# A change to a kernel

A Trainium2 kernel in Tile for eight cores. Each change is traced through the code before it is run; then its result is given, and at the end why.

## The inputs

From the reference program:

~~~python
D_MODEL = 2048
BATCH = 1
SEQ = 256
DEPTH = 2
MLSTM_WIDTH = D_MODEL
MLSTM_HEADS = 4
MLSTM_HEAD_DIM = MLSTM_WIDTH // MLSTM_HEADS
CHUNK = 128
QK_CONV = 5
FGATE_BIAS_LO = 3.0
FGATE_BIAS_HI = 6.0
CONV_WIDTH = D_MODEL
CONV_KERNEL = 31
EPS = 1e-6
_SIZES = (MLSTM_WIDTH,) * 5 + (4 * MLSTM_HEADS,) + (CONV_WIDTH,) * 3 + (D_MODEL,) * 2
N_IN = int(sum(_SIZES))
_OFFSETS = tuple(int(o) for o in np.cumsum(_SIZES)[:-1])
GATE_OFFSET = 5 * MLSTM_WIDTH
kernel_name = "bidir_mlstm_conformer_conv_gated_hybrid"
_drawn_inputs = setup_float32
def setup_float32(seed: int = 0) -> dict:
    key = jax.random.key(0)
    ks = jax.random.split(key, 16)
    f32 = jnp.float32
    L, D, H = DEPTH, D_MODEL, MLSTM_HEADS
    nrm = lambda k, shape, scale: scale * jax.random.normal(k, shape, f32)
    x = nrm(ks[0], (BATCH, SEQ, D), 1.0)
    norm_w = 1.0 + nrm(ks[1], (L, D), 0.02)
    w_in = nrm(ks[2], (L, D, N_IN), D ** -0.5)
    b_in = nrm(ks[3], (L, N_IN), 0.02)
    f_bias = jnp.linspace(FGATE_BIAS_LO, FGATE_BIAS_HI, H, dtype=f32)
    b_in = b_in.at[:, GATE_OFFSET + H:GATE_OFFSET + 2 * H].add(f_bias)
    b_in = b_in.at[:, GATE_OFFSET + 3 * H:GATE_OFFSET + 4 * H].add(f_bias)
    qk_conv_w = nrm(ks[4], (L, QK_CONV, 2 * MLSTM_WIDTH), QK_CONV ** -0.5)
    mlstm_norm_w = 1.0 + nrm(ks[5], (L, MLSTM_WIDTH), 0.02)
    w_a = nrm(ks[6], (L, MLSTM_WIDTH, D), MLSTM_WIDTH ** -0.5)
    dw_w = nrm(ks[7], (L, CONV_KERNEL, CONV_WIDTH), CONV_KERNEL ** -0.5)
    dw_b = nrm(ks[8], (L, CONV_WIDTH), 0.02)
    ln_w = 1.0 + nrm(ks[9], (L, CONV_WIDTH), 0.02)
    ln_b = nrm(ks[10], (L, CONV_WIDTH), 0.02)
    w_b = nrm(ks[11], (L, CONV_WIDTH, D), CONV_WIDTH ** -0.5)
    w_out = nrm(ks[12], (L, D, D), D ** -0.5)
    final_norm_w = 1.0 + nrm(ks[13], (D,), 0.02)
    return {"x": x, "norm_w": norm_w, "w_in": w_in, "b_in": b_in,
            "qk_conv_w": qk_conv_w, "mlstm_norm_w": mlstm_norm_w, "w_a": w_a,
            "dw_w": dw_w, "dw_b": dw_b, "ln_w": ln_w, "ln_b": ln_b, "w_b": w_b,
            "w_out": w_out, "final_norm_w": final_norm_w}
def setup_float32(seed=0):
    import zlib
    import numpy as np
    out = dict(_drawn_inputs(seed))
    spreads = {}
    factors = {'norm_w': 3.038,
     'mlstm_norm_w': 6.278,
     'dw_b': 5.337,
     'ln_w': 8.0,
     'ln_b': 8.0,
     'final_norm_w': 2.778}
    for name, (base, spread) in spreads.items():
        noise = np.random.default_rng([zlib.crc32(name.encode()), seed]).standard_normal(out[name].shape)
        drawn = base * np.exp(spread * noise) if base else spread * noise
        out[name] = __import__('jax').numpy.asarray(drawn.astype(out[name].dtype))
    for name, factor in factors.items():
        out[name] = (out[name] * factor).astype(out[name].dtype)
    return out
def setup_inputs():
    return {k: jnp.asarray(v).astype(jnp.bfloat16) for k, v in setup_float32(0).items()}
~~~

## The kernel

This version passes the check below. Parts that the changes do not touch are left out, as marked.

~~~python
import concourse.bass as bass
from concourse import mybir
from concourse.libnrt import (
    PhysicalAddress,
    get_dma_mask_from_physical,
    logical_to_physical_core_id,
)
BF = mybir.dt.bfloat16
F32 = mybir.dt.float32
AF = mybir.ActivationFunctionType
OP = mybir.AluOpType
AX = mybir.AxisListType
POOL = mybir.EngineType.Pool
L, S, D, KT = 2, 256, 2048, 16
HD = 512
EPS = 1e-6
GATE = 5 * D
NW = 6
PT, HT = 20, 10
ORDER_ONLY = mybir.DependencyInfo(mybir.DependencyClass.NoSync, mybir.DependencyReason.DATA)
SYNC = mybir.DependencyInfo(mybir.DependencyClass.Sync, mybir.DependencyReason.DATA)
N8 = ("core_a", "core_b", "hbm")
GROUPS = [list(range(8))]
R_NW, R_B, R_QK, R_MW, R_DW, R_DB, R_LW, R_LB, R_FW = 0, 2, 22, 42, 44, 106, 108, 110, 112
NROW = 114
Q, K, V, O, ZA, GA_, GB_, ZB, MGA, MGB = range(10)
def sec_off(s):
    return s * D if s < 5 else 5 * D + 16 + (s - 5) * D
def input_shard_spec():
    return {
        "w_a": (None, None, N8), "w_b": (None, None, N8), "w_out": (None, None, N8),
        "mlstm_norm_w": (None, N8), "dw_w": (None, None, N8), "dw_b": (None, N8),
        "ln_w": (None, N8), "ln_b": (None, N8), "final_norm_w": (N8,),
    }
def kernel(tc, ins, outs):
    nc = tc.nc
    out = outs[0][0]
    act, vec, pe, pool = nc.scalar, nc.vector, nc.tensor, nc.gpsimd
    from contextlib import ExitStack
    with ExitStack() as st:
        cp = st.enter_context(tc.sbuf_pool(name="c", bufs=1))
        wp = st.enter_context(tc.sbuf_pool(name="w", bufs=1))
        gp = st.enter_context(tc.sbuf_pool(name="g", bufs=1))
        sp = st.enter_context(tc.sbuf_pool(name="s", bufs=1))
        pacc = st.enter_context(tc.psum_pool(name="pacc", bufs=5))
        psm = st.enter_context(tc.psum_pool(name="psm", bufs=3))
        FR = mybir.dt.float32r
        warm = cp.tile([128, 1], F32, name="warm")
        vec.memset(warm[:], 0.0)
        act.activation(warm[:], warm[:], AF.Tanh)
        onesb = cp.tile([128, 128], BF, name="onesb")
        vec.memset(onesb[:], 1.0)
        ident = cp.tile([128, 128], BF, name="ident")
        pool.affine_select(out=ident[:], in_=onesb[:], pattern=[[-1, 128]], compare_op=OP.is_equal, fill=0.0, base=0, channel_multiplier=1)
        x = ins["x"][0]
        xt = [[sp.tile([128, D // 2], BF, name=f"xt{h}{t}") for t in range(2)] for h in range(2)]
        def load_x(h):
            for t, eng in ((0, nc.sync), (1, nc.sync if h else nc.scalar)):
                eng.dma_start(out=xt[h][t][:], in_=x[t * 128:(t + 1) * 128, h * (D // 2):(h + 1) * (D // 2)])
        load_x(0)
        nw0r = cp.tile([16, 128], BF, name="nw0r")
        nc.scalar.dma_start(out=nw0r[:], in_=ins["norm_w"][0].rearrange("(r c) -> r c", c=128))
        xo = cp.tile([128, 2, 256], BF, name="xo")
        prow = [cp.tile([NROW, 128], BF, name=f"prow{l}") for l in range(L)]
        vbr = [cp.tile([1, 272], BF, name=f"vbr{l}") for l in range(L)]
# ... lines 66 to 91 left out
        ORDER = (GB_, GA_, Q, V, K, O, ZB, ZA, MGB, MGA, "w_b", "w_a", "w_out")
        W = [{}, {}]
        LOADS = [(l, s, h) for l in range(L) for s in ORDER for h in range(2)]
        li = [0]
        def load_half(l, s, h, after=None):
            if s not in W[l]:
                W[l][s] = wp.tile([128, KT, 272], BF, name="w", bufs=NW)
# ... lines 99 to 107 left out
            if after is not None:
                for d in ld:
                    tc.add_manual_dep(d.ins, after.ins.name, SYNC, reason="load order")
        def load_w(after=None, halves=2):
            for _ in range(halves):
                if li[0] >= len(LOADS):
                    return
                load_half(*LOADS[li[0]], after)
                li[0] += 1
# ... lines 117 to 122 left out
        for _ in range(4):
            load_w()
        load_params(1, nc.sync, nc.sync, nc.sync, lambda: pid_s, nc.sync, lambda: pid_s)
        fwr = cp.tile([1, 256], BF, name="fwr")
        nc.sync.dma_start(out=fwr[:], in_=ins["final_norm_w"].rearrange("(o c) -> o c", o=1))
        identf = cp.tile([128, 128], F32, name="identf")
        up = cp.tile([128, 128], F32, name="up")
        lo = cp.tile([128, 128], F32, name="lo")
        onesf = cp.tile([128, 128], F32, name="onesf")
        onesr = cp.tile([128, 128], FR, name="onesr")
        mask = cp.tile([128, 2, 2, 256], BF, name="mask")
        mhalf = cp.tile([128, 2], F32, name="mhalf")
        eps8 = cp.tile([128, 8], F32, name="eps8")
        vec.memset(eps8[:], EPS / 8)
        lgz = cp.tile([128, 4], F32, name="lgz")
        vec.memset(lgz[:], 0.0)
        vec.memset(mhalf[:], -0.5)
        vec.memset(onesf[:], 1.0)
        vec.tensor_copy(onesr[:], onesf[:])
        vec.tensor_copy(identf[:], ident[:])
        def late_constants():
            vec.memset(mask[:], 0.0)
            pool.affine_select(out=up[:], in_=onesf[:], pattern=[[1, 128]], compare_op=OP.is_ge, fill=0.0, base=0, channel_multiplier=-1)
            pool.affine_select(out=lo[:], in_=onesf[:], pattern=[[-1, 128]], compare_op=OP.is_ge, fill=0.0, base=0, channel_multiplier=1)
            for t in range(2):
                pool.affine_select(out=mask[:, 0, t, :], in_=mask[:, 0, t, :], pattern=[[-1, 256]], compare_op=OP.is_ge, fill=-1e30, base=128 * t, channel_multiplier=1)
                pool.affine_select(out=mask[:, 1, t, :], in_=mask[:, 1, t, :], pattern=[[1, 256]], compare_op=OP.is_ge, fill=-1e30, base=-128 * t, channel_multiplier=-1)
        def pairbuf(name):
            return [gp.tile([128, 8, 256], BF, name=f"{name}{j}") for j in range(2)]
        gxs = [gp.tile([128, 8, 2], F32, name=f"gxs{l}") for l in range(L)]
        gcs = [gp.tile([128, 8, 4], F32, name=f"gcs{l}") for l in range(L)]
        psx = [gp.tile([128, 2, 256], BF, name=f"psx{l}") for l in range(L)]
        hsx = [gp.tile([128, 2], F32, name=f"hsx{l}") for l in range(L)]
        gya, gc, gm = pairbuf("gya"), pairbuf("gc"), pairbuf("gm")
        gxj = [pairbuf("gx"), gya]
        shared = [t[:] for t in gxj[0] + gxs + gcs + psx + hsx + gya + gc + gm]
        par, parh, parq, vbb, dgc = [], [], [], [], []
        def make_params(l):
            pt = psm.tile([128, NROW], BF, name="small")
            pe.transpose(pt[:], prow[l][:], ident[0:NROW, 0:NROW])
            p = cp.tile([128, NROW], F32, name=f"par{l}")
            ph = cp.tile([128, NROW], F32, name=f"parh{l}")
            pq = cp.tile([128, NROW], F32, name=f"parq{l}")
            vec.tensor_copy(p[:], pt[:])
            vec.tensor_scalar(ph[:], p[:], 0.5, None, op0=OP.mult)
            vec.tensor_scalar(pq[:], p[:], 0.25, None, op0=OP.mult)
            pv = psm.tile([128, 272], F32, name="small")
            pe.matmul(pv[:], lhsT=onesb[0:1, :], rhs=vbr[l][:], start=True, stop=True)
            vb = cp.tile([128, 272], F32, name=f"vbb{l}")
            vec.tensor_copy(vb[:], pv[:])
            par.append(p)
            parh.append(ph)
            parq.append(pq)
            vbb.append(vb)
        def make_diag(l):
            dd = []
            for j in range(2):
                for a, b_ in ((0, HT), (HT, PT)):
                    d = cp.tile([128, HT, 128], BF, name=f"dgc{j}{a}")
                    n = b_ - a
                    pool.affine_select(out=d[:, 0:n, :],
                                       in_=par[l][:, R_DW + j + 2 * a:R_DW + j + 2 * b_ - 1:2].unsqueeze(2).broadcast_to([128, n, 128]),
                                       pattern=[[0, n], [-1, 128]], compare_op=OP.is_equal, fill=0.0, base=0, channel_multiplier=1)
                    dd.append(d)
            dgc.append(dd)
        def col(t, r, j=0):
            return t[:, r + j:r + j + 1]
        bcast_i = [None]
        def bcast(cols, n, name, exact=False):
            dt_ = F32 if exact else FR
            dg = sp.tile([128, n, 128], dt_, name="dg" + name)
            vec.tensor_tensor(dg[:], identf[:].unsqueeze(1).broadcast_to([128, n, 128]),
                              cols.unsqueeze(2).broadcast_to([128, n, 128]), op=OP.mult)
            ps = psm.tile([128, n * 128], F32, name="small")
            bcast_i[0] = pe.matmul(ps[:], lhsT=(onesf if exact else onesr)[:], rhs=dg[:].rearrange("p a b -> p (a b)"), start=True, stop=True)
            return ps
        hnj = [cp.tile([128, 8, 256], BF, name=f"hn{j}") for j in range(2)]
        nwp = psm.tile([128, 16], BF, name="small")
        pe.transpose(nwp[:], nw0r[:], ident[0:16, 0:16])
        nw0 = cp.tile([128, 16], F32, name="nw0")
        vec.tensor_copy(nw0[:], nwp[:])
        rs4 = cp.tile([128, 2, 2], F32, name="rs4")
        rs0 = cp.tile([128, 2], F32, name="rs0")
        x_i = []
        def x_in(k):
            h, kk = k // 8, k % 8
            tp = psm.tile([128, 256], BF, name="small")
            for t in range(2):
                tp_i = pe.transpose(tp[:, t * 128:(t + 1) * 128], xt[h][t][:, kk * 128:(kk + 1) * 128], ident[:])
            dst = hnj[k % 2][:, k // 2, :]
            x_i.append(vec.tensor_scalar(dst, tp[:], nw0[:, k:k + 1], None, op0=OP.mult))
            return tp_i
        for k in range(8):
            tp_i = x_in(k)
        for h in range(2):
            for t in range(2):
                junk = sp.tile([128, D // 2], BF, name="junk", bufs=2)
                act.activation(junk[:], xt[h][t][:], AF.Square, accum_out=rs4[:, h, t:t + 1])
        cpadv = [cp.tile([128, 286], BF, name=f"cpad{j}") for j in range(2)]
        qkpad = [cp.tile([128, 260], BF, name=f"qkpad{i}") for i in range(4)]
        xres = cp.tile([128, 2, 256], F32, name="xres")
        def rstd_bcast(rr):
            prb = bcast(rr, 2, "r")
            rb = sp.tile([128, 256], F32, name="rb")
            vec.tensor_copy(rb[:], prb[:])
            return rb
        def rstd_of(sums):
            rr = sp.tile([128, 2], F32, name="rr")
            if sums is rs0:
                vec.tensor_scalar(rr[:], sums[:], 1.0 / D, EPS, op0=OP.mult, op1=OP.add)
            else:
                rj = sp.tile([128, 2, 8], F32, name="rj")
                for t in range(2):
                    vec.scalar_tensor_tensor(rj[:, t, :], sums[:, :, t], 1.0 / D, eps8[:], op0=OP.mult, op1=OP.add, accum_out=rr[:, t:t + 1])
            pool.tensor_tensor(rr[:], rr[:], mhalf[:, 0:2], op=OP.pow)
            return rr
        def init_rest():
            for j in range(2):
                tp = psm.tile([128, 256], BF, name="small")
                for t in range(2):
                    pe.transpose(tp[:, t * 128:(t + 1) * 128], xo[:, t, j * 128:(j + 1) * 128], ident[:])
                vec.tensor_copy(xres[:, j, :], tp[:])
            for j in range(2):
                vec.memset(cpadv[j][:], 0.0)
            for i in range(4):
                vec.memset(qkpad[i][:], 0.0)
            late_constants()
        with tc.collective(replica_groups=GROUPS, shared_outs=shared, sems=26) as cc:
            sem_i = [0]
            def bc(dst, src, pat="R p f -> S p R f"):
                s = cc.sems[sem_i[0]]
                sem_i[0] += 1
                inc = cc.remote_dma_broadcast_einops(dst, src, remote_sem=s, repeat=pat)
                cc.wait_inc(s, inc, acquire=[dst])
            def pair(dst, src):
                s = cc.sems[sem_i[0]]
                sem_i[0] += 1
                n = None
                for arm in tc.SwitchCoreId([POOL], n=128):
                    peer = logical_to_physical_core_id(arm.logical ^ 1, arm.node_id_4)
                    pa = PhysicalAddress.from_phys(peer)
                    mask_ = get_dma_mask_from_physical(arm.pa.phys, peer)
                    assert n is None or n == mask_.bit_count()
                    n = mask_.bit_count()
                    cc.remote_dma(dst, src, remote_sem=s, pid=pa.pnc, routing_id=pa.rid, dma_engine_mask=mask_)
                cc.wait_inc(s, n, acquire=[dst])
            for l in range(L):
                if l == 0:
                    xraw = hnj
                    korder = list(range(KT))
                else:
                    xraw = gxj[l - 1]
                    korder = list(range(0, KT, 2)) + list(range(1, KT, 2))
                xk = lambda k: xraw[k % 2][:, k // 2, :]
                def follow(later, *earlier):
                    for e in earlier:
                        tc.add_manual_dep(later.ins, e.ins.name, ORDER_ONLY, reason="issue order")
                def mm(ps, w, j, ks, src, first, last, behind=()):
                    for i, k in enumerate(ks):
                        m = pe.matmul(ps, lhsT=w[:, k, j * 128:(j + 1) * 128], rhs=src(k),
                                      start=(first and i == 0), stop=(last and i == len(ks) - 1))
                        if i == 0:
                            follow(m, *behind)
                    return m
                tail = []
                def proj(s, *behind, load=True):
                    ps = pacc.tile([128, 2, 256], F32, name="acc")
                    for j in range(2):
                        b = list(behind[j]) if j < len(behind) else []
                        m = mm(ps[:, j, :], W[l][s], j, korder, xk, True, True, tail + b)
                        tail[:] = [m]
                    if load:
                        load_w()
                    return ps
                accs = {}
                order4 = [(GB_, 0), (GB_, 1), (GA_, 0), (GA_, 1)]
                for sj in order4:
                    accs[sj] = pacc.tile([128, 256], F32, name="acc")
                for h in range(2):
# ... lines 302 to 309 left out
                    if h == 0:
                        if l == 0:
                            tc.add_manual_dep(vec.tensor_tensor(rs0[:], rs4[:, 0, :], rs4[:, 1, :], op=OP.add).ins, x_i[-1].ins.name,
# ... lines 313 to 325 left out
                P, PH, PQ = par[l], parh[l], parq[l]
                rb2 = rb[:].unsqueeze(1).broadcast_to([128, 2, 256])
                def scaled(ps, *behind):
                    t = sp.tile([128, 2, 256], F32, name="usc", bufs=2)
                    follow(vec.tensor_tensor(t[:], ps[:], rb2, op=OP.mult), *behind)
                    return t
                def biased(dst, u, s, scale=1.0, func=AF.Identity, pb=None, behind=()):
                    pb = pb if pb is not None else P
                    for j in range(2):
                        a_ = act.activation(dst[:, j, :], u[:, j, :], func, bias=col(pb, R_B + 2 * s, j), scale=scale)
                        follow(a_, *behind)
                cb = sp.tile([128, 2, 256], BF, name="cb")
                for j in range(2):
                    ub = sp.tile([128, 256], F32, name="ub", bufs=2)
                    ua = sp.tile([128, 256], F32, name="ua", bufs=2)
# ... lines 341 to 345 left out
                qk = [sp.tile([128, 256], BF, name=f"qk{i}") for i in range(4)]
                def short_conv(si, s):
# ... lines 348 to 351 left out
                    for j in range(2):
                        i = si * 2 + j
                        a = sp.tile([128, 256], F32, name="qacc", bufs=2)
# ... lines 355 to 361 left out
                        tq = sp.tile([128, 256], F32, name="tq", bufs=2)
# ... lines 363 to 365 left out
                vt = sp.tile([128, 2, 256], BF, name="vt")
                gt = sp.tile([128, 2, 4], F32, name="gt")
                for t in range(2):
                    pv = pacc.tile([128, 272], F32, name="acc")
# ... lines 370 to 374 left out
                    vg = sp.tile([128, 16], F32, name="vg", bufs=2)
# ... lines 376 to 379 left out
                lg = sp.tile([128, 2, 2], F32, name="lg")
                fv = gt[:].rearrange("p t (d g) -> p d t g", g=2)
                iv, ff = fv[:, :, :, 0], fv[:, :, :, 1]
                ab = sp.tile([128, 2, 2], F32, name="ab")
# ... lines 384 to 388 left out
                pg = psm.tile([128, 4], F32, name="small")
# ... lines 390 to 392 left out
                gcum = sp.tile([128, 4], F32, name="gcum")
                vec.tensor_copy(gcum[:], pg[:])
                aa = sp.tile([128, 4], F32, name="aa")
# ... lines 396 to 398 left out
                am = sp.tile([128, 4, 256], F32, name="am")
                mx = sp.tile([128, 4], F32, name="mx")
                em = sp.tile([128, 4], F32, name="em")
# ... lines 402 to 407 left out
                wt = sp.tile([128, 4, 256], F32, name="wt")
# ... lines 409 to 412 left out
                for j in range(2):
                    ca = None
                    for tap in range(PT, 31):
                        pr = sp.tile([128, 256], F32, name="cprod", bufs=11) if ca is not None else sp.tile([128, 256], F32, name=f"cacc{j}")
# ... lines 417 to 425 left out
                sco = sp.tile([128, 2, 256], BF, name="sco")
                for t in range(2):
                    ps = psm.tile([128, 256], F32, name="small")
                    for j in range(2):
                        pe.matmul(ps[:], lhsT=qk[j][:, t * 128:(t + 1) * 128], rhs=qk[2 + j][:], start=(j == 0), stop=(j == 1))
                    sco_i = act.activation(sco[:, t, :], ps[:], AF.Copy, scale=0.25 * HD ** -0.5)
                pair(psx[l][:], sco[:])
                csq = sp.tile([128, 2, 256], BF, name="csq")
                for j in range(2):
                    pc = pacc.tile([128, 256], F32, name="acc")
                    for tap in range(PT):
                        pe.matmul(pc[:], lhsT=dgc[l][2 * j + tap // HT][:, tap % HT, :], rhs=cpadv[j][:, tap:tap + 256], start=(tap == 0), stop=(tap == PT - 1))
                    vec.tensor_tensor(cb[:, j, :], pc[:], cacc[j][:], op=OP.add)
                    act.activation(csq[:, j, :], cb[:, j, :], AF.Square)
                pst = psm.tile([128, 4], F32, name="small")
                for qi, srcb in enumerate((cb, csq)):
                    for t in range(2):
                        for j in range(2):
                            pe.matmul(pst[:, qi * 2 + t:qi * 2 + t + 1], lhsT=srcb[:, j, t * 128:(t + 1) * 128], rhs=onesb[:, 0:1], start=(j == 0), stop=(j == 1))
                cst = sp.tile([128, 4], F32, name="cst")
                cst_i = vec.tensor_copy(cst[:], pst[:])
                bc(gcs[l][:], cst[:])
                if l == 0:
                    make_params(1)
                    pfw = psm.tile([128, 256], F32, name="small")
                    pe.matmul(pfw[:], lhsT=onesb[0:1, :], rhs=fwr[:], start=True, stop=True)
                    fwb = cp.tile([128, 256], F32, name="fwb")
                    act.activation(fwb[:], pfw[:], AF.Copy, scale=0.5)
                u = scaled(proj(O, load=False))
                load_w(nmx_i)
                load_w()
                load_w()
                to = sp.tile([128, 2, 256], F32, name="to")
                biased(to, u, O, 0.5, AF.Tanh, PH)
                lst = sp.tile([128, 4], F32, name="lst")
                vec.tensor_reduce(lst[:], gcs[l][:].rearrange("p r c -> p c r"), axis=AX.X, op=OP.add)
                vec.tensor_scalar(lst[:], lst[:], 1.0 / D, None, op0=OP.mult)
                mu, m2 = lst[:, 0:2], lst[:, 2:4]
                ls2 = sp.tile([128, 4], F32, name="ls2")
                vec.tensor_tensor(ls2[:, 0:2], mu, mu, op=OP.mult)
                vec.tensor_tensor(ls2[:, 0:2], m2, ls2[:, 0:2], op=OP.subtract)
                lsa_i = vec.tensor_scalar(ls2[:, 0:2], ls2[:, 0:2], 0.0, EPS, op0=OP.max, op1=OP.add)
                pool.tensor_tensor(ls2[:, 0:2], ls2[:, 0:2], mhalf[:, 0:2], op=OP.pow)
                ssum = sp.tile([128, 2, 256], F32, name="ssum")
                follow(vec.tensor_tensor(ssum[:], sco[:], psx[l][:], op=OP.add), nmx_i)
                den = sp.tile([128, 4], F32, name="den")
                for d in range(2):
                    for t in range(2):
                        i = 2 * d + t
                        w_i = vec.scalar_tensor_tensor(wt[:, i, :], ssum[:, t, :], 1.0, wt[:, i, :], op0=OP.mult, op1=OP.mult, accum_out=den[:, i:i + 1])
                        if i == 0:
                            follow(w_i, lsa_i)
                vec.scalar_tensor_tensor(den[:], den[:], -1.0, den[:], op0=OP.mult, op1=OP.max)
                vec.tensor_tensor(den[:], den[:], em[:], op=OP.max)
                vec.reciprocal(den[:], den[:])
                pt = sp.tile([128, 2, 256], BF, name="pt")
                for t in range(2):
                    vec.tensor_scalar(wt[:, 2 + t, :], wt[:, 2 + t, :], den[:, 2 + t:3 + t], None, op0=OP.mult)
                    pt_i = vec.scalar_tensor_tensor(pt[:, t, :], wt[:, t, :], den[:, t:t + 1], wt[:, 2 + t, :], op0=OP.mult, op1=OP.add)
                ptp = psm.tile([128, 2, 256], BF, name="small")
                for t in range(2):
                    for sb in range(2):
                        ptp_i = pe.transpose(ptp[:, sb, t * 128:(t + 1) * 128], pt[:, t, sb * 128:(sb + 1) * 128], ident[:])
                pT = sp.tile([128, 2, 256], BF, name="pT")
                pT_i = act.activation(pT[:], ptp[:], AF.Copy)
                ph_ = psm.tile([128, 2, 256], F32, name="small")
                for j in range(2):
                    for sb in range(2):
                        ph_i = pe.matmul(ph_[:, j, :], lhsT=vt[:, sb, j * 128:(j + 1) * 128], rhs=pT[:, sb, :], start=(sb == 0), stop=(sb == 1))
                ht = sp.tile([128, 2, 256], F32, name="ht")
                ht_i = vec.scalar_tensor_tensor(ht[:], to[:], 1.0, ph_[:], op0=OP.add, op1=OP.mult)
                ls_i = vec.scalar_tensor_tensor(ls2[:, 2:4], mu, -1.0, ls2[:, 0:2], op0=OP.mult, op1=OP.mult)
                follow(ls_i, pt_i)
                plb = bcast(ls2[:], 4, "l")
                plb_i = bcast_i[0]
                cn = sp.tile([128, 2, 256], F32, name="xt10")
                vec.tensor_tensor(cn[:], cb[:], plb[:, 0:256].unsqueeze(1).broadcast_to([128, 2, 256]), op=OP.mult)
                vec.tensor_tensor(cn[:], cn[:], plb[:, 256:512].unsqueeze(1).broadcast_to([128, 2, 256]), op=OP.add)
                u = scaled(proj(ZB, load=False), pt_i)
                zb = sp.tile([128, 2, 256], F32, name="zb")
                tzb = sp.tile([128, 2, 256], F32, name="xt01")
                biased(zb, u, ZB, 0.25, AF.Identity, PQ, [pT_i])
                biased(tzb, u, ZB, 0.5, AF.Tanh, PH)
                vec.scalar_tensor_tensor(zb[:], tzb[:], 1.0, zb[:], op0=OP.add, op1=OP.mult)
                hsq = sp.tile([128, 2, 256], BF, name="hsq")
                hsq_i = act.activation(hsq[:], ht[:], AF.Square)
                pst = psm.tile([128, 2], F32, name="small")
                for t in range(2):
                    for j in range(2):
                        hst_i = pe.matmul(pst[:, t:t + 1], lhsT=hsq[:, j, t * 128:(t + 1) * 128], rhs=onesb[:, 0:1], start=(j == 0), stop=(j == 1))
                hst = sp.tile([128, 2], F32, name="hst")
                hstc_i = vec.tensor_copy(hst[:], pst[:])
                pair(hsx[l][:], hst[:])
                cv = sp.tile([128, 2, 256], F32, name="xt11")
                tcv = sp.tile([128, 2, 256], F32, name="junk", bufs=2)
                cf = sp.tile([128, 2, 256], BF, name="cf")
                for j in range(2):
                    act.activation(cv[:, j, :], cn[:, j, :], AF.Identity, bias=col(P, R_LB, j), scale=col(P, R_LW, j))
                    act.activation(tcv[:, j, :], cn[:, j, :], AF.Tanh, bias=col(PH, R_LB, j), scale=col(PH, R_LW, j))
                    vec.scalar_tensor_tensor(cv[:, j, :], tcv[:, j, :], 1.0, cv[:, j, :], op0=OP.add, op1=OP.mult)
                    vec.tensor_tensor(cf[:, j, :], cv[:, j, :], zb[:, j, :], op=OP.mult)
                    bc(gc[j][:], cf[:, j, :])
                u = scaled(proj(ZA, [], [ptp_i], load=False), pt_i, ls_i, ht_i)
                load_w(hstc_i)
                za = sp.tile([128, 2, 256], F32, name="za")
                tz = sp.tile([128, 2, 256], F32, name="xt00")
                biased(za, u, ZA, 0.5, AF.Identity, PH, [hsq_i])
                biased(tz, u, ZA, 0.5, AF.Tanh, PH)
                for j in range(2):
                    vec.tensor_scalar(za[:, j, :], za[:, j, :], col(P, R_MW, j), None, op0=OP.mult)
                    vec.scalar_tensor_tensor(za[:, j, :], tz[:, j, :], 1.0, za[:, j, :], op0=OP.add, op1=OP.mult)
                u = scaled(proj(MGB, [ph_i, plb_i], [hst_i], load=False), hstc_i)
                mgb = sp.tile([128, 2, 256], F32, name="mgb")
                biased(mgb, u, MGB, 0.5, AF.Tanh, PH)
                hr = sp.tile([128, 2], F32, name="hr")
                vec.tensor_tensor(hr[:], hst[:], hsx[l][:], op=OP.add)
                vec.tensor_scalar(hr[:], hr[:], 1.0 / HD, 4 * EPS, op0=OP.mult, op1=OP.add)
                pool.tensor_tensor(hr[:], hr[:], mhalf[:, 0:2], op=OP.pow)
                phb = bcast(hr[:], 2, "h")
                phb_i = bcast_i[0]
                vec.tensor_tensor(ht[:], ht[:], za[:], op=OP.mult)
                ya = sp.tile([128, 2, 256], BF, name="ya")
                for j in range(2):
                    ya_i = vec.tensor_tensor(ya[:, j, :], ht[:, j, :], phb[:], op=OP.mult)
                    bc(gya[j][:], ya[:, j, :])
                if l == 0:
                    make_diag(1)
                load_w(ya_i, halves=3)
                u = scaled(proj(MGA, load=False))
                mga = sp.tile([128, 2, 256], F32, name="mga")
                biased(mga, u, MGA, 0.5, AF.Tanh, PH)
                jk = list(range(0, KT, 2)) + list(range(1, KT, 2))
                mg = sp.tile([128, 2, 256], BF, name="mg")
                psa, psb = [], []
                for j in range(2):
                    psb.append(pacc.tile([128, 256], F32, name="acc"))
                    last = mm(psb[j][:], W[l]["w_b"], j, jk, lambda k: gc[k % 2][:, k // 2, :], True, True, tail + ([phb_i] if j else []))
                    tail[:] = [last]
                    vec.scalar_tensor_tensor(mgb[:, j, :], mgb[:, j, :], 1.0, psb[j][:], op0=OP.add, op1=OP.mult)
                for j in range(2):
                    psa.append(pacc.tile([128, 256], F32, name="acc"))
                    last = mm(psa[j][:], W[l]["w_a"], j, jk, lambda k: gya[k % 2][:, k // 2, :], True, True, tail)
                    tail[:] = [last]
                    vec.scalar_tensor_tensor(mga[:, j, :], mga[:, j, :], 1.0, psa[j][:], op0=OP.add, op1=OP.mult)
                    vec.tensor_tensor(mg[:, j, :], mga[:, j, :], mgb[:, j, :], op=OP.add)
                    bc(gm[j][:], mg[:, j, :])
                pso = [pacc.tile([128, 256], F32, name="acc") for _ in range(2)]
                gmk = lambda k: gm[k % 2][:, k // 2, :]
                if l + 1 < L:
                    first_h = []
                    for h in range(2):
                        for j in range(2):
                            m = mm(pso[j][:], W[l]["w_out"], j, jk[8 * h:8 * h + 8], gmk, h == 0, h == 1)
                            first_h.append(m)
                    load_w(first_h[0], halves=1)
                    xw = sp.tile([128, 2, 256], BF, name="xw")
                    xnw = sp.tile([128, 2, 256], F32, name="xt00")
                    for j in range(2):
                        vec.tensor_scalar(xnw[:, j, :], xres[:, j, :], col(par[l + 1], R_NW, j), None, op0=OP.mult)
                    xsq = sp.tile([128, 2, 256], BF, name="xsq")
                    for j in range(2):
                        vec.scalar_tensor_tensor(xw[:, j, :], pso[j][:], col(parh[l + 1], R_NW, j), xnw[:, j, :], op0=OP.mult, op1=OP.add)
                        bc(gxj[l][j][:], xw[:, j, :])
                        vec.scalar_tensor_tensor(xres[:, j, :], pso[j][:], 0.5, xres[:, j, :], op0=OP.mult, op1=OP.add)
                    for j in range(2):
                        act.activation(xsq[:, j, :], xres[:, j, :], AF.Square)
                    pst = psm.tile([128, 2], F32, name="small")
                    for t in range(2):
                        for j in range(2):
                            pe.matmul(pst[:, t:t + 1], lhsT=xsq[:, j, t * 128:(t + 1) * 128], rhs=onesb[:, 0:1], start=(j == 0), stop=(j == 1))
                    xst = sp.tile([128, 2], F32, name="xst")
                    vec.tensor_copy(xst[:], pst[:])
                    bc(gxs[l][:], xst[:])
                    xhi = cp.tile([128, 2, 256], BF, name="xhi")
                    xlo = cp.tile([128, 2, 256], BF, name="xlo")
                    vec.tensor_copy(xhi[:], xres[:])
                    vec.tensor_tensor(xlo[:], xres[:], xhi[:], op=OP.subtract)
                    ident2 = cp.tile([128, 384], BF, name="ident2")
                    vec.memset(ident2[:], 0.0)
                    vec.tensor_scalar(ident2[:, 128:256], ident[:], 2.0, None, op0=OP.mult)
                else:
                    xst = sp.tile([128, 2], F32, name="xst")
                    xf = sp.tile([128, 2, 256], BF, name="xf")
                    xsq = sp.tile([128, 2, 256], BF, name="xsq")
                    for t in range(2):
                        ts_ = slice(t * 128, (t + 1) * 128)
                        for i, src in enumerate((xhi, xlo)):
                            for j in range(2):
                                pe.matmul(pso[t][:], lhsT=src[:, j, ts_], rhs=ident2[:, 128 - 128 * j:384 - 128 * j], start=(i == 0 and j == 0), stop=False)
                    for h in range(2):
                        for t in range(2):
                            ts_ = slice(t * 128, (t + 1) * 128)
                            for i, k in enumerate(jk[8 * h:8 * h + 8]):
                                pe.matmul(pso[t][:], lhsT=gmk(k)[:, ts_], rhs=W[l]["w_out"][:, k, 0:256], start=False, stop=(h == 1 and i == 7))
                    for t in range(2):
                        vec.tensor_tensor(xf[:, t, :], pso[t][:], fwb[:], op=OP.mult)
                        act.activation(xsq[:, t, :], pso[t][:], AF.Square, scale=0.5, accum_out=xst[:, t:t + 1])
                    bc(gxj[l][0][:], xf[:, 0, :])
                    bc(gxs[l][:], xst[:])
                    bc(gxj[l][1][:], xf[:, 1, :])
                    rr = rstd_of(gxs[l])
                    for t in range(2):
                        g = gxj[l][t]
                        for hh in range(2):
                            r0 = 4 * hh
                            act.activation(g[:, r0 + 3:r0 + 4, :], g[:, r0 + 3:r0 + 4, :], AF.Copy, scale=rr[:, t:t + 1])
                            vec.tensor_scalar(g[:, r0:r0 + 3, :], g[:, r0:r0 + 3, :], rr[:, t:t + 1], None, op0=OP.mult)
                            nc.sync.dma_start(out=out[t * 128:(t + 1) * 128, r0 * 256:(r0 + 4) * 256], in_=g[:, r0:r0 + 4, :].rearrange("p r c -> p (r c)"))
~~~

## The check

Each version is built for the chip and then run in the instruction-level simulator with its race detector on. The run must end, and the outputs must be finite and agree with the reference within bounds. A version can fail by a data race, a semaphore race, a deadlock, NaN or inf, wrong values, a read of memory that it has not written, or a refusal by the build. The simulator fills memory that was never written with NaN and refuses most reads of bytes that still belong to an earlier tile. Tile gives a tile its slot at its first write; tiles of one tag take their slots in the order in which the code first writes them, while other ready work may be reordered; a deadlock over slots is found when the kernel is built. The race detector takes semaphore waits and drains, with what follows from them, as order. Queue order serves between TensorE's matmuls and transposes, except in the row-tile case below; on another engine it does not order a compute instruction's write after an earlier compute instruction's read, whatever the distance. It also counts as data races, when nothing orders them, two engines on one PSUM bank and 32-partition quadrant, reads included; two matmuls from different row tiles of one tiling mode into one bank and quadrant; and two Pool instructions in which different Q7 cores both read or both write the same 16 partitions, the cores being counted from each operand's start partition. A wait on an engine's compute instruction covers its earlier compute instructions. Most reads of SBUF or PSUM bytes last written under another tensor's name are refused, padding included.

## Change 1, to the kernel above

~~~diff
--- before.py
+++ after.py
@@ -23,6 +23,7 @@
 GROUPS = [list(range(8))]
 R_NW, R_B, R_QK, R_MW, R_DW, R_DB, R_LW, R_LB, R_FW = 0, 2, 22, 42, 44, 106, 108, 110, 112
 NROW = 114
+ALL, T0, T1 = slice(0, 256), slice(0, 128), slice(128, 256)
 Q, K, V, O, ZA, GA_, GB_, ZB, MGA, MGB = range(10)
 def sec_off(s):
     return s * D if s < 5 else 5 * D + 16 + (s - 5) * D
@@ -149,13 +150,14 @@
                 pool.affine_select(out=mask[:, 1, t, :], in_=mask[:, 1, t, :], pattern=[[1, 256]], compare_op=OP.is_ge, fill=-1e30, base=-128 * t, channel_multiplier=-1)
         def pairbuf(name):
             return [gp.tile([128, 8, 256], BF, name=f"{name}{j}") for j in range(2)]
-        gxs = [gp.tile([128, 8, 2], F32, name=f"gxs{l}") for l in range(L)]
+        gxs = [gp.tile([128, 8, 2 - l], F32, name=f"gxs{l}") for l in range(L)]
+        gxs2 = gp.tile([128, 8, 1], F32, name="gxs2")
         gcs = [gp.tile([128, 8, 4], F32, name=f"gcs{l}") for l in range(L)]
         psx = [gp.tile([128, 2, 256], BF, name=f"psx{l}") for l in range(L)]
         hsx = [gp.tile([128, 2], F32, name=f"hsx{l}") for l in range(L)]
         gya, gc, gm = pairbuf("gya"), pairbuf("gc"), pairbuf("gm")
         gxj = [pairbuf("gx"), gya]
-        shared = [t[:] for t in gxj[0] + gxs + gcs + psx + hsx + gya + gc + gm]
+        shared = [t[:] for t in gxj[0] + gxs + [gxs2] + gcs + psx + hsx + gya + gc + gm]
         par, parh, parq, vbb, dgc = [], [], [], [], []
         def make_params(l):
             pt = psm.tile([128, NROW], BF, name="small")
@@ -247,7 +249,7 @@
             for i in range(4):
                 vec.memset(qkpad[i][:], 0.0)
             late_constants()
-        with tc.collective(replica_groups=GROUPS, shared_outs=shared, sems=26) as cc:
+        with tc.collective(replica_groups=GROUPS, shared_outs=shared, sems=28) as cc:
             sem_i = [0]
             def bc(dst, src, pat="R p f -> S p R f"):
                 s = cc.sems[sem_i[0]]
@@ -452,9 +454,6 @@
                     fwb = cp.tile([128, 256], F32, name="fwb")
                     act.activation(fwb[:], pfw[:], AF.Copy, scale=0.5)
                 u = scaled(proj(O, load=False))
-                load_w(nmx_i)
-                load_w()
-                load_w()
                 to = sp.tile([128, 2, 256], F32, name="to")
                 biased(to, u, O, 0.5, AF.Tanh, PH)
                 lst = sp.tile([128, 4], F32, name="lst")
@@ -467,7 +466,11 @@
                 lsa_i = vec.tensor_scalar(ls2[:, 0:2], ls2[:, 0:2], 0.0, EPS, op0=OP.max, op1=OP.add)
                 pool.tensor_tensor(ls2[:, 0:2], ls2[:, 0:2], mhalf[:, 0:2], op=OP.pow)
                 ssum = sp.tile([128, 2, 256], F32, name="ssum")
-                follow(vec.tensor_tensor(ssum[:], sco[:], psx[l][:], op=OP.add), nmx_i)
+                ssum_i = vec.tensor_tensor(ssum[:], sco[:], psx[l][:], op=OP.add)
+                follow(ssum_i, nmx_i)
+                load_w(ssum_i)
+                load_w()
+                load_w()
                 den = sp.tile([128, 4], F32, name="den")
                 for d in range(2):
                     for t in range(2):
@@ -526,7 +529,7 @@
                     vec.tensor_tensor(cf[:, j, :], cv[:, j, :], zb[:, j, :], op=OP.mult)
                     bc(gc[j][:], cf[:, j, :])
                 u = scaled(proj(ZA, [], [ptp_i], load=False), pt_i, ls_i, ht_i)
-                load_w(hstc_i)
+                load_w(hstc_i, halves=1)
                 za = sp.tile([128, 2, 256], F32, name="za")
                 tz = sp.tile([128, 2, 256], F32, name="xt00")
                 biased(za, u, ZA, 0.5, AF.Identity, PH, [hsq_i])
@@ -543,7 +546,8 @@
                 pool.tensor_tensor(hr[:], hr[:], mhalf[:, 0:2], op=OP.pow)
                 phb = bcast(hr[:], 2, "h")
                 phb_i = bcast_i[0]
-                vec.tensor_tensor(ht[:], ht[:], za[:], op=OP.mult)
+                htz_i = vec.tensor_tensor(ht[:], ht[:], za[:], op=OP.mult)
+                load_w(htz_i, halves=1)
                 ya = sp.tile([128, 2, 256], BF, name="ya")
                 for j in range(2):
                     ya_i = vec.tensor_tensor(ya[:, j, :], ht[:, j, :], phb[:], op=OP.mult)
@@ -556,27 +560,29 @@
                 biased(mga, u, MGA, 0.5, AF.Tanh, PH)
                 jk = list(range(0, KT, 2)) + list(range(1, KT, 2))
                 mg = sp.tile([128, 2, 256], BF, name="mg")
-                psa, psb = [], []
-                for j in range(2):
-                    psb.append(pacc.tile([128, 256], F32, name="acc"))
-                    last = mm(psb[j][:], W[l]["w_b"], j, jk, lambda k: gc[k % 2][:, k // 2, :], True, True, tail + ([phb_i] if j else []))
+                for j in range(2):
+                    psb = pacc.tile([128, 256], F32, name="acc")
+                    last = mm(psb[:], W[l]["w_b"], j, jk, lambda k: gc[k % 2][:, k // 2, :], True, True, tail + ([phb_i] if j == 0 else []))
                     tail[:] = [last]
-                    vec.scalar_tensor_tensor(mgb[:, j, :], mgb[:, j, :], 1.0, psb[j][:], op0=OP.add, op1=OP.mult)
-                for j in range(2):
-                    psa.append(pacc.tile([128, 256], F32, name="acc"))
-                    last = mm(psa[j][:], W[l]["w_a"], j, jk, lambda k: gya[k % 2][:, k // 2, :], True, True, tail)
-                    tail[:] = [last]
-                    vec.scalar_tensor_tensor(mga[:, j, :], mga[:, j, :], 1.0, psa[j][:], op0=OP.add, op1=OP.mult)
-                    vec.tensor_tensor(mg[:, j, :], mga[:, j, :], mgb[:, j, :], op=OP.add)
-                    bc(gm[j][:], mg[:, j, :])
-                pso = [pacc.tile([128, 256], F32, name="acc") for _ in range(2)]
+                    vec.scalar_tensor_tensor(mgb[:, j, :], mgb[:, j, :], 1.0, psb[:], op0=OP.add, op1=OP.mult)
+                    for ts_ in (ALL,) if j == 0 else (T0, T1):
+                        psa = pacc.tile([128, ts_.stop - ts_.start], F32, name="acc")
+                        last = mm(psa[:], W[l]["w_a"], j, jk, lambda k: gya[k % 2][:, k // 2, ts_], True, True, tail)
+                        tail[:] = [last]
+                        vec.scalar_tensor_tensor(mga[:, j, ts_], mga[:, j, ts_], 1.0, psa[:], op0=OP.add, op1=OP.mult)
+                        vec.tensor_tensor(mg[:, j, ts_], mga[:, j, ts_], mgb[:, j, ts_], op=OP.add)
+                        bc(gm[j][:, :, ts_], mg[:, j, ts_])
                 gmk = lambda k: gm[k % 2][:, k // 2, :]
                 if l + 1 < L:
                     first_h = []
-                    for h in range(2):
-                        for j in range(2):
-                            m = mm(pso[j][:], W[l]["w_out"], j, jk[8 * h:8 * h + 8], gmk, h == 0, h == 1)
-                            first_h.append(m)
+                    pso = [[pacc.tile([128, 128], F32, name="acc") for _ in range(2)] for _ in range(2)]
+                    for j in range(2):
+                        for h in range(2):
+                            for t, ts_ in enumerate((T0, T1)):
+                                m = mm(pso[j][t][:], W[l]["w_out"], j, jk[8 * h:8 * h + 8], lambda k: gmk(k)[:, ts_], h == 0, h == 1, tail)
+                                tail[:] = [m]
+                                if t == 0 and h == 0 and j == 0:
+                                    first_h.append(m)
                     load_w(first_h[0], halves=1)
                     xw = sp.tile([128, 2, 256], BF, name="xw")
                     xnw = sp.tile([128, 2, 256], F32, name="xt00")
@@ -584,9 +590,11 @@
                         vec.tensor_scalar(xnw[:, j, :], xres[:, j, :], col(par[l + 1], R_NW, j), None, op0=OP.mult)
                     xsq = sp.tile([128, 2, 256], BF, name="xsq")
                     for j in range(2):
-                        vec.scalar_tensor_tensor(xw[:, j, :], pso[j][:], col(parh[l + 1], R_NW, j), xnw[:, j, :], op0=OP.mult, op1=OP.add)
+                        for t, ts_ in enumerate((T0, T1)):
+                            vec.scalar_tensor_tensor(xw[:, j, ts_], pso[j][t][:], col(parh[l + 1], R_NW, j), xnw[:, j, ts_], op0=OP.mult, op1=OP.add)
                         bc(gxj[l][j][:], xw[:, j, :])
-                        vec.scalar_tensor_tensor(xres[:, j, :], pso[j][:], 0.5, xres[:, j, :], op0=OP.mult, op1=OP.add)
+                        for t, ts_ in enumerate((T0, T1)):
+                            vec.scalar_tensor_tensor(xres[:, j, ts_], pso[j][t][:], 0.5, xres[:, j, ts_], op0=OP.mult, op1=OP.add)
                     for j in range(2):
                         act.activation(xsq[:, j, :], xres[:, j, :], AF.Square)
                     pst = psm.tile([128, 2], F32, name="small")
@@ -604,30 +612,35 @@
                     vec.memset(ident2[:], 0.0)
                     vec.tensor_scalar(ident2[:, 128:256], ident[:], 2.0, None, op0=OP.mult)
                 else:
-                    xst = sp.tile([128, 2], F32, name="xst")
+                    pso = [pacc.tile([128, 256], F32, name="acc") for _ in range(2)]
                     xf = sp.tile([128, 2, 256], BF, name="xf")
                     xsq = sp.tile([128, 2, 256], BF, name="xsq")
+                    xst = [sp.tile([128, 1], F32, name=f"xst{t}") for t in range(2)]
+                    gxt = [gxs[l], gxs2]
                     for t in range(2):
                         ts_ = slice(t * 128, (t + 1) * 128)
                         for i, src in enumerate((xhi, xlo)):
                             for j in range(2):
-                                pe.matmul(pso[t][:], lhsT=src[:, j, ts_], rhs=ident2[:, 128 - 128 * j:384 - 128 * j], start=(i == 0 and j == 0), stop=False)
-                    for h in range(2):
-                        for t in range(2):
-                            ts_ = slice(t * 128, (t + 1) * 128)
-                            for i, k in enumerate(jk[8 * h:8 * h + 8]):
-                                pe.matmul(pso[t][:], lhsT=gmk(k)[:, ts_], rhs=W[l]["w_out"][:, k, 0:256], start=False, stop=(h == 1 and i == 7))
+                                m = pe.matmul(pso[t][:], lhsT=src[:, j, ts_], rhs=ident2[:, 128 - 128 * j:384 - 128 * j], start=(i == 0 and j == 0), stop=False)
                     for t in range(2):
+                        ts_ = slice(t * 128, (t + 1) * 128)
+                        for i, k in enumerate(jk):
+                            m = pe.matmul(pso[t][:], lhsT=gmk(k)[:, ts_], rhs=W[l]["w_out"][:, k, 0:256], start=False, stop=(i == 15))
+                            if i == 0:
+                                follow(m, *tail)
+                        tail[:] = [m]
                         vec.tensor_tensor(xf[:, t, :], pso[t][:], fwb[:], op=OP.mult)
-                        act.activation(xsq[:, t, :], pso[t][:], AF.Square, scale=0.5, accum_out=xst[:, t:t + 1])
-                    bc(gxj[l][0][:], xf[:, 0, :])
-                    bc(gxs[l][:], xst[:])
-                    bc(gxj[l][1][:], xf[:, 1, :])
-                    rr = rstd_of(gxs[l])
+                        act.activation(xsq[:, t, :], pso[t][:], AF.Square, scale=0.5, accum_out=xst[t][:])
+                        bc(gxt[t][:], xst[t][:])
+                        bc(gxj[l][t][:], xf[:, t, :])
                     for t in range(2):
+                        rj = sp.tile([128, 8], F32, name="rj1", bufs=2)
+                        rt = sp.tile([128, 1], F32, name="rt", bufs=2)
+                        vec.scalar_tensor_tensor(rj[:], gxt[t][:, :, 0], 1.0 / D, eps8[:], op0=OP.mult, op1=OP.add, accum_out=rt[:])
+                        pool.tensor_tensor(rt[:], rt[:], mhalf[:, 0:1], op=OP.pow)
                         g = gxj[l][t]
                         for hh in range(2):
                             r0 = 4 * hh
-                            act.activation(g[:, r0 + 3:r0 + 4, :], g[:, r0 + 3:r0 + 4, :], AF.Copy, scale=rr[:, t:t + 1])
-                            vec.tensor_scalar(g[:, r0:r0 + 3, :], g[:, r0:r0 + 3, :], rr[:, t:t + 1], None, op0=OP.mult)
+                            act.activation(g[:, r0 + 3:r0 + 4, :], g[:, r0 + 3:r0 + 4, :], AF.Copy, scale=rt[:])
+                            vec.tensor_scalar(g[:, r0:r0 + 3, :], g[:, r0:r0 + 3, :], rt[:], None, op0=OP.mult)
                             nc.sync.dma_start(out=out[t * 128:(t + 1) * 128, r0 * 256:(r0 + 4) * 256], in_=g[:, r0:r0 + 4, :].rearrange("p r c -> p (r c)"))
~~~

### Trace

1. The hunks, in diff order.
 - Slices ALL, T0, T1 are added.
 - gxs[1] shrinks to [128,8,1]; gxs2 [128,8,1] is new and joins `shared`; sems go from 26 to 28.
 - Three load_w calls move from behind nmx_i to behind ssum_i.
 - load_w(hstc_i) becomes one half, and another half follows htz_i.
 - The w_b/w_a loops merge. For j=1, w_a splits into T0 and T1, with one gm broadcast each.
 - Layer 0 w_out uses four [128,128] PSUM tiles; xw and xres are written per t.
 - Layer 1 w_out runs t by t. Each t sends its statistic (gxs[1] or gxs2) and then xf into gxj[1][t]; the rstd is computed per t.

2. Semaphore count. Before, each layer had psx, gcs, hsx, two gc, two gya and two gm, which is 9, plus 3 at its end: 24 in all, with sems=26. Every buffer in `shared` is accounted for by a printed send, so 2 were spare. Now each layer has 10, layer 0 ends with 3 and layer 1 with 4. The total is 27, the highest index is 26, and 28 semaphores cover it. Each send takes a fresh semaphore, so no wait can be met by another send's increments.

3. Shapes. `bc(gm[j][:, :, ts_], mg[:, j, ts_])` has destination [128,8,128] and source [128,128], which fits "R p f -> S p R f". gxt[t] is [128,8,1] and xst[t] is [128,1], so f=1. In layer 1, `rstd_of(gxs[l])` is replaced. Any use of gxs[0] still finds [128,8,2], because 2 - 0 = 2.

4. Could the moved loads starve a projection or close a cycle? The number of halves is unchanged: 6 after ssum_i, 1 + 1 instead of 2, then 3 and 1. Their order comes from li. load_half is partly left out, so its body is not judged. Printed per-layer calls take 12 halves. If the left-out ones take 14, 22 halves (through w_b) are issued before O, and the delayed ones are w_a, w_out and next-layer sections. ssum needs sco and psx; htz needs ZA and ht. Neither needs a delayed load, so the sync edges point backwards only.

5. PSUM slots. pacc has 5 slots of one bank each. The new first-write order is psb0, psa0, psb1, psa T0, psa T1, then pso00, pso01, pso10, pso11. pso00 takes an earlier slot once its Vector reader is done, and that reader needs only earlier matmuls. `tail` chains the groups, so nothing waits on a later instruction. Each group has its own bank, so a `start` in one cannot clear another's bits; the Trainium skill's PSUM page says such a clear covers a whole bank for the quadrants written. In layer 0, h=0 starts and h=1 stops in the same tile. In layer 1 the ident2 matmul starts each pso[t], and the final stop is i==15. The lambdas over ts_ are called inside mm at once, so late binding does no harm.

6. New small operands. rt is written by the accum_out of a Vector op, raised to -0.5 on Pool in SBUF, then read as a [128,1] scale by Scalar and Vector. Those bytes are written under their own name first. xst0 and xst1 are written by accum_out before their send. rj1 and rt have two slots for two trips. SBUF growth is a few hundred bytes at most, so no sum is needed.

7. Moving phb_i to j == 0 places the first w_b group behind the phb matmul. That needs hr, hence hsx from the peer, sent well before gc is consumed. No cycle arises.

8. Remote buffers reused across cores. `gxj = [pairbuf("gx"), gya]`, so in layer 1 `bc(gxj[l][t][:], xf[:, t, :])` writes gya[t] on all cores. A core B must have finished its w_a matmuls, which read `gya[k % 2][:, k // 2, ts_]`, before another core A writes there. What orders A's write after B's read? bc shows only an increment at the receiver and a wait there; no printed line has the receiver tell the sender that it is free. The order must come from data that B sent.

9. Before the change, pso[0] on A read gm[0] and gm[1]. B sent gm[1] after its last w_a group (j=1, all 256 columns), so A's xf[0] implied that B's gya reads were over.

10. After the change, B runs psa for j=0 ALL, then j=1 T0, sends gm[1][:, :, 0:128], and only then runs j=1 T1: 16 matmuls reading columns 128:256 of gya[0] (k even) and gya[1] (k odd). On A, t=0 reads `gmk(k)[:, ts_]` with ts_ = 0:128, thus gm[0] columns 0:128 and gm[1] columns 0:128. These wait for B's ALL and T0 sends. The T1 send fills other columns, so t=0 need not wait for it.

11. Is there another line that closes it? `follow(m, *tail)` puts A's w_out behind A's own T1 group, but says nothing of B's. The wait on B, `cc.wait_inc(s, inc, acquire=[dst])`, holds B's readers of gxj[1][0]; it does not hold A's write. The preceding bc(gxt[0]) would close it if its wait blocked A's queue before the xf[0] send, since B's xst[0] follows B's T1 group. But xf[:, 0, :] takes no operand from gxt, and no printed line makes that send depend on that wait. Which engine carries the wait is not printed.

12. So A may write its block of gya[0], all 256 columns on every partition, while B's PE still reads columns 128:256 of that block. For t=1 the gap closes: pso[1] reads gm[1] columns 128:256, which B sends after its T1 group. Layer 0 closes too: xw goes to gx, a separate buffer.

13. gm itself: layer 1 writes of gm on B follow layer 1 exchanges (gx, gcs) that B sent after its layer 0 w_out matmuls finished, so those reads are over. The output stage waits on all of gxj[1][t] before scaling in place.

14. Weighing. Semaphores, slots, shapes, loads and layer 0 close. The one open place is the remote write of xf[0] into gya[0] against a peer's T1 w_a matmuls, opened because t=0 now depends on only half of gm[1]. A detector that counts semaphore order would report it whatever the timing. The doubt is whether the wait on gxt[0] or gm T1 sits in front of the send on one queue. The forecast is a data race on gya[0].

Verdict before the run: it fails with a data race (chance of passing: 40 in 100).

### Result

The version failed with a data race.

~~~text
concourse.bass_interp.WorkerRaceCondition: Worker process crashed during simulation: 1 (exit code 1), 3 (exit code 1), 4 (exit code 1), 5 (exit code 1), 6 (exit code 1), 7 (exit code 1), 8 (exit code 1)
Worker 1 raised bass_rust.RaceCondition: Multi-core race on gya0_212: prior op issued by core 0, current op issued by core 7 (detected on core 0)
WRITE(gya0_212) without proper synchronization with prior op READ(gya0_212) which is core 0 PE instruction #2074, but this WRITE is only synchronized with core 0 PE instructions through #2058.
Prior Instruction I-2665 :  PE Matmult out=[dt.float32@acc_2657_set:[[128, 128], [1, 128]]] in=[dt.bfloat16@gya0_212_set+1920:[[2048, 128], [1, 128]], dt.bfloat16@w_2204_set+3936:[[4352, 128], [1, 128]]] start_tensor_calc=False stop_tensor_calc=False tile_size=(128, 128) tile_position=(0, 0) ldweights=False  layer=timed_kernel
Current Instruction I-2712 :  PL RemoteDMABroadcastHostgenTriggerAnt wait:S[DMAHOSTGEN1_88]>=96 out=[dt.bfloat16@gya0_212_set:[[2048, 128], [1, 2048]]] in=[dt.bfloat16@xf_2680_set:[[512, 128], [1, 256]]] contiguous_bytes=512 remote_sem=125 remote_sem_name=collective_24_88 local_sem_update=SyncUpdate(sync_type='semaphore', id=150, ant_name='DMAHOSTGEN1_88', update_mode='sem-add-imm', update_value=16, update_reg=None) src_stride_d=0 src_stride_i=262144 src_stride_j=0 dst_stride_s=512 dst_stride_i=262144 dst_stride_j=0 dim_i=128 dim_j=1 dst_shared=False cce=0 cce_dtype=0 replica_group_size=8 port [cut]
Prior Instruction Traceback:
File "kernel.py", line 570, in kernel
last = mm(psa[:], W[l]["w_a"], j, jk, lambda k: gya[k % 2][:, k // 2, ts_], True, True, tail)
File "kernel.py", line 284, in mm
m = pe.matmul(ps, lhsT=w[:, k, j * 128:(j + 1) * 128], rhs=src(k),
~~~

## Trying a fix

Step 12 names the fault: core 7's write I-2712 sends `xf` into core 0's `gya0`. The prior read, core 0 PE #2074, is j=1, k=14, T1: 1920 = 7*256+128 and 3936 = 14*272+128. The write is synchronized only through #2058. The output needs a buffer already consumed before the T0 send.

~~~diff
--- before.py
+++ after.py
@@ -157,5 +157,5 @@
         hsx = [gp.tile([128, 2], F32, name=f"hsx{l}") for l in range(L)]
         gya, gc, gm = pairbuf("gya"), pairbuf("gc"), pairbuf("gm")
-        gxj = [pairbuf("gx"), gya]
+        gxj = [pairbuf("gx"), gc]
         shared = [t[:] for t in gxj[0] + gxs + [gxs2] + gcs + psx + hsx + gya + gc + gm]
         par, parh, parq, vbb, dgc = [], [], [], [], []
~~~

Each core's `w_b` group for j=1 precedes its `mgb`, hence both `mg` halves and the T0 send. A sender whose `pso[0]` used every core's T0 half is therefore ordered after all printed `gc` reads. Shapes, the shared list and 27 semaphores stay unchanged, with no new SBUF. Layer 1 `gc` sends are consumed before reuse. The remaining risk is an unprinted reader of `gc`, or a hidden fault in the new tail, and both seem small. Chance of passing: 88 in 100.

The patched version passed the check.

The pass confirms that the race on `gya0` is gone and that it hid no second fault that the check finds. It does not test timing, and the patched version was not run on a chip. Aliasing the output to `gc` cures the fault: the two column sends, the t-by-t `w_out` and the per-t statistics all stay, and no wait or buffer is added.

## Why change 1 failed

The deciding rule, that a remote write needs semaphore order after the receiver's reads, comes from the message. `gya` was also the output buffer in the passing kernel, but there `pso[0]` waited for the one send that filled all of `gm[1]`, made after the last `w_a` read.

On a chip, as far as the printed code and message show (not run), only the checker objects: core 0's T1 group needs no further data and directly follows T0, while the write follows an exchange, sixteen matmuls and a DMA.

The trace in hindsight. Steps 10 and 12 decided it.

Step 4 is false for layer 1: "Printed per-layer calls take 12 halves". Layer 0 has 6 + 1 + 1 + 3 + 1 = 12, but the last call stands under `if l + 1 < L`, so layer 1's printed calls ask for only 11. The "14" there was a guess about left-out lines.

Step 2's count holds: layer 0 uses indices 0 to 12, layer 1's ten sends 13 to 22, `gxt[0]` 23, and `xf[:, 0, :]` 24, as in collective_24.

Step 11's doubt over the wait on `gxt[0]` is settled: `cc.wait_inc` as called here executes nothing, and this one does not hold the xf[0] send, which takes no operand from `gxt[0]` and does not write it. Step 14's doubt goes with it. Step 10's "only then" is the order of the code alone: the T1 matmuls wait for no send, and the T0 send does not wait for them.

To carry over. When an exchange is split into column parts, check every reused remote buffer: a result built from the first part alone no longer proves that the peer finished the reads it makes for the later part.
